# A change to a kernel

A Trainium2 kernel in Tile for eight cores. Each change is traced through the code before it is run; then its result is given, and at the end why.

## The reference

~~~python
import jax, jax.numpy as jnp
from jax import lax
import numpy as np
D_MODEL = 1024
BATCH = 1
SEQ = 512
DEPTH = 1
CHUNK = 64
CONV_W = D_MODEL
CONV_A_K = 3
LRU_W = D_MODEL
LRU_HEADS = 8
LRU_BW = LRU_W // LRU_HEADS
CONV_B_K = 4
LRU_C = 8.0
D_FF = 4 * D_MODEL
N_MOD = 6
N_IN = 3 * CONV_W + 2 * LRU_W + 2 * D_MODEL
EPS = 1e-6
SPLITS = (CONV_W, 2 * CONV_W, 3 * CONV_W, 3 * CONV_W + LRU_W,
          3 * CONV_W + 2 * LRU_W, 3 * CONV_W + 2 * LRU_W + D_MODEL)
kernel_name = "hybrid_shortconv_rglru_sandwich_adaln"
def rms_norm(x, g):
    xf = x.astype(jnp.float32)
    y = xf * lax.rsqrt(jnp.mean(xf * xf, axis=-1, keepdims=True) + EPS)
    return (y * g.astype(jnp.float32)).astype(x.dtype)
def causal_dwconv(x, w, b):
    k_w = w.shape[0]
    s = x.shape[1]
    xp = jnp.pad(x, ((0, 0), (k_w - 1, 0), (0, 0)))
    y = b
    for k in range(k_w):
        y = y + xp[:, k:k + s, :] * w[k]
    return y
def block_diag_linear(x, w, b):
    bsz, s, _ = x.shape
    xh = x.reshape(bsz, s, LRU_HEADS, LRU_BW)
    y = jnp.einsum("bshi,hij->bshj", xh, w).reshape(bsz, s, LRU_W)
    return y + b
def _lin_combine(left, right):
    a1, b1 = left
    a2, b2 = right
    return a1 * a2, a2 * b1 + b2
def chunked_linear_scan(a, b):
    bsz, s, w = a.shape
    n = s // CHUNK
    a_c = a.reshape(bsz, n, CHUNK, w)
    b_c = b.reshape(bsz, n, CHUNK, w)
    a_cum, h_loc = lax.associative_scan(_lin_combine, (a_c, b_c), axis=2)
    def step(h_prev, inp):
        a_k, h_k = inp
        h_full = h_k + a_k * h_prev[:, None, :]
        return h_full[:, -1, :], h_full
    h0 = jnp.zeros((bsz, w), a.dtype)
    _, hs = lax.scan(step, h0, (jnp.swapaxes(a_cum, 0, 1), jnp.swapaxes(h_loc, 0, 1)))
    return jnp.swapaxes(hs, 0, 1).reshape(bsz, s, w)
def rg_lru(x, w_r, b_r, w_i, b_i, lam):
    xf = x.astype(jnp.float32)
    r = jax.nn.sigmoid(block_diag_linear(xf, w_r.astype(jnp.float32), b_r.astype(jnp.float32)))
    i = jax.nn.sigmoid(block_diag_linear(xf, w_i.astype(jnp.float32), b_i.astype(jnp.float32)))
    log_a = -LRU_C * r * jax.nn.softplus(-lam.astype(jnp.float32))
    a = jnp.exp(log_a)
    mult = jnp.sqrt(-jnp.expm1(2.0 * log_a))
    h = chunked_linear_scan(a, mult * (i * xf))
    return h.astype(x.dtype)
def hybrid_mixer(h, w_in, conv_a_w, conv_a_b, w_a_out, conv_b_w, conv_b_b,
                 w_gate_r, b_gate_r, w_gate_i, b_gate_i, lru_lambda, w_b_out, w_o):
    proj = h @ w_in
    b_a, c_a, v_a, x_b, g_b, u_a, u_b = jnp.split(proj, SPLITS, axis=-1)
    y_a = b_a * causal_dwconv(c_a * v_a, conv_a_w, conv_a_b)
    x_b = causal_dwconv(x_b, conv_b_w, conv_b_b)
    y_b = rg_lru(x_b, w_gate_r, b_gate_r, w_gate_i, b_gate_i, lru_lambda) * jax.nn.gelu(g_b)
    m = jax.nn.sigmoid(u_a) * (y_a @ w_a_out) + jax.nn.sigmoid(u_b) * (y_b @ w_b_out)
    return m @ w_o
def sq_relu_mlp(h, w_up, w_down):
    return jnp.square(jax.nn.relu(h @ w_up)) @ w_down
def setup_float32(seed: int = 0) -> dict:
    key = jax.random.key(0)
    ks = jax.random.split(key, 24)
    L, D = DEPTH, D_MODEL
    f32 = jnp.float32
    def nrm(k, shape, scale):
        return jax.random.normal(k, shape, f32) * scale
    u = jax.random.uniform(ks[15], (L, LRU_W), f32, 0.9, 0.999)
    return {
        "x": nrm(ks[0], (BATCH, SEQ, D), 1.0),
        "c": nrm(ks[1], (BATCH, D), 1.0),
        "w_mod": nrm(ks[2], (L, D, N_MOD * D), 0.5 * D ** -0.5),
        "b_mod": nrm(ks[3], (L, N_MOD * D), 0.02),
        "g_pre_mix": 1.0 + nrm(ks[4], (L, D), 0.02),
        "g_post_mix": 1.0 + nrm(ks[5], (L, D), 0.02),
        "w_in": nrm(ks[6], (L, D, N_IN), D ** -0.5),
        "conv_a_w": nrm(ks[7], (L, CONV_A_K, CONV_W), CONV_A_K ** -0.5),
        "conv_a_b": nrm(ks[8], (L, CONV_W), 0.02),
        "w_a_out": nrm(ks[9], (L, CONV_W, D), CONV_W ** -0.5),
        "conv_b_w": nrm(ks[10], (L, CONV_B_K, LRU_W), CONV_B_K ** -0.5),
        "conv_b_b": nrm(ks[11], (L, LRU_W), 0.02),
        "w_gate_r": nrm(ks[12], (L, LRU_HEADS, LRU_BW, LRU_BW), LRU_BW ** -0.5),
        "b_gate_r": nrm(ks[13], (L, LRU_W), 0.02),
        "w_gate_i": nrm(ks[14], (L, LRU_HEADS, LRU_BW, LRU_BW), LRU_BW ** -0.5),
        "b_gate_i": nrm(ks[16], (L, LRU_W), 0.02),
        "lru_lambda": jnp.log(u) - jnp.log1p(-u),
        "w_b_out": nrm(ks[17], (L, LRU_W, D), LRU_W ** -0.5),
        "w_o": nrm(ks[18], (L, D, D), D ** -0.5),
        "g_pre_mlp": 1.0 + nrm(ks[19], (L, D), 0.02),
        "g_post_mlp": 1.0 + nrm(ks[20], (L, D), 0.02),
        "w_mlp_up": nrm(ks[21], (L, D, D_FF), D ** -0.5),
        "w_mlp_down": nrm(ks[22], (L, D_FF, D), D_FF ** -0.5),
    }
def reference_float32(x, c, w_mod, b_mod, g_pre_mix, g_post_mix, w_in, conv_a_w, conv_a_b,
              w_a_out, conv_b_w, conv_b_b, w_gate_r, b_gate_r, w_gate_i, b_gate_i,
              lru_lambda, w_b_out, w_o, g_pre_mlp, g_post_mlp, w_mlp_up, w_mlp_down):
    c_act = jax.nn.silu(c)
    for l in range(DEPTH):
        mod = (c_act @ w_mod[l] + b_mod[l])[:, None, :]
        sh_m, sc_m, gt_m, sh_f, sc_f, gt_f = jnp.split(mod, N_MOD, axis=-1)
        h = rms_norm(x, g_pre_mix[l]) * (1.0 + sc_m) + sh_m
        y = hybrid_mixer(h, w_in[l], conv_a_w[l], conv_a_b[l], w_a_out[l],
                         conv_b_w[l], conv_b_b[l], w_gate_r[l], b_gate_r[l],
                         w_gate_i[l], b_gate_i[l], lru_lambda[l], w_b_out[l], w_o[l])
        x = x + gt_m * rms_norm(y, g_post_mix[l])
        h = rms_norm(x, g_pre_mlp[l]) * (1.0 + sc_f) + sh_f
        y = sq_relu_mlp(h, w_mlp_up[l], w_mlp_down[l])
        x = x + gt_f * rms_norm(y, g_post_mlp[l])
    return x
_drawn_inputs = setup_float32
def setup_float32(seed=0):
    import zlib
    import numpy as np
    out = dict(_drawn_inputs(seed))
    spreads = {}
    factors = {'g_pre_mix': 5.911,
     'g_post_mix': 8.0,
     'conv_a_b': 64.0,
     'conv_b_b': 64.0,
     'b_gate_r': 200.0,
     'b_gate_i': 200.0,
     'g_pre_mlp': 28.139,
     'g_post_mlp': 104.964}
    for name, (base, spread) in spreads.items():
        noise = np.random.default_rng([zlib.crc32(name.encode()), seed]).standard_normal(out[name].shape)
        drawn = base * np.exp(spread * noise) if base else spread * noise
        out[name] = __import__('jax').numpy.asarray(drawn.astype(out[name].dtype))
    for name, factor in factors.items():
        out[name] = (out[name] * factor).astype(out[name].dtype)
    return out
def setup_inputs():
    return {k: jnp.asarray(v).astype(jnp.bfloat16) for k, v in setup_float32(0).items()}
def reference(**inputs):
    out = reference_float32(**{k: v.astype(jnp.float32) for k, v in inputs.items()})
    return jax.tree.map(lambda v: v.astype(jnp.bfloat16), out)
~~~

## The kernel

This version passes the check below.

~~~python
from concourse import mybir
import concourse.bass as bass
from concourse.libnrt import PhysicalAddress, get_dma_mask_from_physical, logical_to_physical_core_id
from concourse.masks import make_identity
AX = ("core_a", "core_b", "hbm")
ACT = mybir.ActivationFunctionType
ALU = mybir.AluOpType
GROUPS = [list(range(8))]
def input_shard_spec():
    last2 = (None, AX)
    return {
        "c": (None, AX),
        "w_mod": (None, AX, None),
        "conv_a_w": (None, None, AX),
        "conv_a_b": last2,
        "conv_b_w": (None, None, AX),
        "conv_b_b": last2,
        "w_gate_r": (None, AX, None, None),
        "b_gate_r": last2,
        "w_gate_i": (None, AX, None, None),
        "b_gate_i": last2,
        "lru_lambda": last2,
        "w_a_out": (None, None, AX),
        "w_b_out": (None, None, AX),
        "w_mlp_up": (None, None, AX),
        "w_mlp_down": (None, AX, None),
    }
def kernel(tc, ins, outs):
    nc = tc.nc
    bf = mybir.dt.bfloat16
    f32 = mybir.dt.float32
    P = 128
    D = 1024
    S = 512
    K = 8
    T = 64
    EPS = 1e-6
    with tc.sbuf_pool(name="sb", bufs=1) as sb, tc.psum_pool(name="ps", bufs=8) as ps:
        def st(shape, dt, name, tag=None):
            return sb.tile(shape, dt, name=name, tag=tag or name)
        def bank(name, shape=None, dt=f32):
            return ps.tile(shape or [P, S], dt, name=name, tag="bank")
        held = {
            "modA": ("ya0", "ya1", "yb0", "yb1", "modB", "m0", "m1", "modC", "h20", "h21"),
            "m1": ("modD", "dn00", "dn01", "dn10"),
            "h21": ("dn11", "out0", "out1"),
        }
        def exchange(name, dst, src, sems=1, behind=None, **kw):
            with tc.collective(replica_groups=GROUPS, shared_outs=[dst], sems=sems, stream=name) as cc:
                r = cc.sems[0]
                inc = cc.remote_dma_broadcast_einops(dst, src, remote_sem=r, **kw)
                trigger = [one for one in nc.cur_bb.bb.instructions if "Trigger" in type(one).__name__][-1]
                cc.wait_inc(r, inc, acquire=[dst])
            if behind is not None:
                tc.add_manual_dep(trigger, behind.name,
                                  mybir.DependencyInfo(mybir.DependencyClass.NoSync, mybir.DependencyReason.SCHED_ONLY),
                                  reason="the later chunk's partial sums first")
            for other in held.pop(name, ()):
                tc.hold_ready_signals(GROUPS, trigger, stream=other)
            return trigger
        def gather(name, dst, src):
            with tc.collective(replica_groups=GROUPS, shared_outs=[dst], sems=1, stream=name) as cc:
                r = cc.sems[0]
                for arm in tc.SwitchCoreId([mybir.EngineType.Pool]):
                    rank = arm.logical % 8
                    base = arm.logical - rank
                    cores = [logical_to_physical_core_id(base + q, arm.node_id_4) for q in range(8)]
                    masks = [get_dma_mask_from_physical(q, cores[0]) for q in cores]
                    root = PhysicalAddress.from_phys(cores[0], node_id=arm.node_id_4)
                    cc.remote_dma(dst[:, rank, :], src, remote_sem=r, pid=root.pnc, routing_id=root.rid, dma_engine_mask=masks[rank])
                    if rank == 0:
                        cc.wait_inc(r, sum(bin(m).count("1") for m in masks), acquire=[dst])
        def after(load, producer):
            tc.add_manual_dep(load.ins, producer.ins.name,
                              mybir.DependencyInfo(mybir.DependencyClass.Sync, mybir.DependencyReason.DATA),
                              reason="load paced behind an exchange")
        with tc.manual_schedule(engines={mybir.EngineType.PE}):
            def order(later, earlier, reason):
                tc.add_manual_dep(later.ins, earlier.ins.name,
                                  mybir.DependencyInfo(mybir.DependencyClass.NoSync, mybir.DependencyReason.SCHED_ONLY),
                                  reason=reason)
            table = {"load": None, "since": []}
            def act_tables(name):
                load = nc.scalar.preload_act_table_set(name)
                for one in table["since"]:
                    order(load, one, "table set still in use")
                table["load"], table["since"] = load, []
            def act(*args, **kw):
                one = nc.scalar.activation(*args, **kw)
                order(one, table["load"], "table set")
                table["since"].append(one)
                return one
            last_load = [None]
            def load(out, in_, gate=None):
                one = nc.sync.dma_start(out=out, in_=in_)
                if last_load[0] is not None:
                    order(one, last_load[0], "load order")
                last_load[0] = one
                if gate is not None:
                    after(one, gate)
                return one
            LNEXP, GELUTANH = "natural_log_exp_and_others", "gelu_apprx_tanh_and_others"
            xt = st([P, 4, D], bf, "xt", "gath")
            def load_x(i):
                load(xt[:, i, :], ins["x"][0][i * P:(i + 1) * P, :])
            act_tables(LNEXP)
            load_x(0)
            cT = st([P, 1], bf, "cT")
            with tc.high_priority():
                nc.gpsimd.dma_start(out=cT[:], in_=ins["c"][0].rearrange("(p j) -> p j", j=1))
            wma = st([P, 2048], bf, "wma")
            load(wma[:], ins["w_mod"][0][:, 0:2048])
            for i in range(1, 4):
                load_x(i)
            pid = nc.sync.partition_id()
            ident = st([P, P], bf, "ident")
            with tc.high_priority():
                make_identity(nc, ident[:])
            w_in = ins["w_in"][0].rearrange("(k p) (s c) -> p k s c", p=P, s=7)
            seg_w = {}
            def load_seg(s, gate=None):
                w = st([P, K, P], bf, f"win{s}")
                seg_w[s] = w
                return load(w[:], w_in[:, :, s, bass.ds(pid * P, P)], gate)
            BA, CA, VA, XB, GB, UA, UB = range(7)
            load_seg(XB)
            class Rows:
                def __init__(self, name, items, gate=None):
                    self.tile = st([P, P], bf, name)
                    self.pos = {}
                    self.name = name
                    pos = 0
                    nc.vector.memset(self.tile[:], 0.0)
                    for item, n, eng in items:
                        src = ins[item][0]
                        src = src if len(src.shape) == 2 else src.rearrange("(t q) -> t q", q=P)
                        row = (load if eng is nc.sync else eng.dma_start)(self.tile[pos:pos + n, :], src)
                        if gate is not None:
                            after(row, gate)
                        self.pos[item] = pos
                        pos += n
                def columns(self):
                    pv = bank(self.name + "_ps", [P, P], bf)
                    nc.tensor.transpose(pv[:], self.tile[:], ident[:])
                    self.cols = st([P, P], f32, self.name + "_cols")
                    self.copied = nc.vector.tensor_copy(self.cols[:], pv[:])
                def __call__(self, item, i=0, n=1):
                    o = self.pos[item] + i
                    return self.cols[:, o:o + n]
            ra = Rows("ra", [("b_mod", 48, nc.scalar), ("g_pre_mix", 8, nc.scalar)])
            ones = st([P, P], bf, "ones")
            nc.vector.memset(ones[:], 1.0)
            epst = st([P, 1], f32, "epst")
            nc.vector.memset(epst[:], EPS)
            tiny = st([P, 1], f32, "tiny")
            nc.vector.memset(tiny[:], 1e-18)
            xb = st([P, S + 3], bf, "xb")
            nc.vector.memset(xb[:, 0:3], 0.0)
            cva = st([P, S + 2], bf, "cva")
            nc.vector.memset(cva[:, 0:2], 0.0)
            filler = st([P, S], bf, "filler")
            nc.vector.memset(filler[:], 0.5)
            o_last = st([P, 8, 256], bf, "o_last")
            Z = 257
            spread = [st([P, 4 * Z], bf, f"spread{i}") for i in range(3)]
            def spots(tile, lo, hi):
                return tile[:].rearrange("p (q z) -> p q z", z=Z)[:, lo:hi, 0:256].rearrange("p q (a t w) -> p q a t w", a=2, w=4)[:, :, :, :, 0]
            ce = st([P, 1], f32, "ce")
            act(ce[:], cT[:], ACT.Exp, scale=-1.0)
            cd = st([P, 1], f32, "cd")
            nc.vector.tensor_scalar_add(cd[:], ce[:], 1.0)
            nc.vector.reciprocal(cd[:], cd[:])
            cact = st([P, 1], bf, "cact")
            nc.vector.tensor_mul(cact[:], cd[:], cT[:])
            mod = st([P, 48], f32, "mod")
            def mod_part(w, n, name):
                pm = bank(name + "_ps", [P, n])
                for t in range(n):
                    nc.tensor.matmul(pm[:, t:t + 1], w[:, t * P:(t + 1) * P], cact[:], start=True, stop=True)
                mine = st([P, n], f32, name + "_mine")
                sent = nc.vector.tensor_copy(mine[:], pm[:])
                got = st([P, 8, n], f32, name + "_got")
                exchange(name, got[:], mine[:], sems=16 if name == "modA" else 1, repeat="R p f -> S p R f")
                return got, sent
            def mod_sum(got, lo, n):
                first = nc.vector.tensor_reduce(mod[:, lo:lo + n], got[:].rearrange("p r f -> p f r"), axis=mybir.AxisListType.X, op=ALU.add)
                nc.vector.tensor_add(mod[:, lo:lo + n], mod[:, lo:lo + n], ra("b_mod", lo, n))
                return first
            scratch = bank("scratch")
            def warm(n):
                for _ in range(n):
                    nc.tensor.matmul(scratch[:], filler[:, 0:P], filler[:], start=True, stop=True)
            xn = st([P, 4, D], bf, "xn")
            ssx = st([P, 4, 2], f32, "ssx")
            rsx = st([P, 4], f32, "rsx")
            junk = st([P, D], bf, "junk")
            junk2 = st([P, D], bf, "junk2")
            pxT = [bank(f"pxT{j}", [P, 2, S], bf) for j in range(4)]
            done = {}
            def x_tile(i):
                F = 512
                ttr = nc.vector.tensor_tensor_reduce(out=junk2[:, F:], in0=xt[:, i, F:], in1=xt[:, i, F:], scale=1.0 / D, scalar=EPS, op0=ALU.mult,
                                               op1=ALU.add, accum_out=ssx[:, i, 1:2])
                if i == 1:
                    order(ttr, modA_sent, "modulation first")
                    order(ttr, ra.copied, "modulation first")
                sq = act(junk[:, 0:F], xt[:, i, 0:F], ACT.Square, accum_out=ssx[:, i, 0:1])
                if i >= 2:
                    order(sq, done[i - 1][0], "one tile after another")
                if i == 2:
                    order(sq, done[i - 1][1], "one tile after another")
                if i == 3:
                    order(ttr, done[1][2], "one tile after another")
                ln = act(rsx[:, i:i + 1], ssx[:, i, 0:1], ACT.Ln, bias=ssx[:, i, 1:2], scale=1.0 / D)
                ex = act(rsx[:, i:i + 1], rsx[:, i:i + 1], ACT.Exp, scale=-0.5)
                norm = nc.vector.tensor_scalar(xn[:, i, :], xt[:, i, :], rsx[:, i:i + 1], None, op0=ALU.mult)
                done[i] = (ln, ex, norm)
                for k in range(K):
                    nc.tensor.transpose(pxT[k // 2][:, k % 2, i * P:(i + 1) * P], xn[:, i, k * P:(k + 1) * P], ident[:])
                return norm
            ra.columns()
            rb = Rows("rb", [("conv_b_w", 4, nc.sync), ("conv_b_b", 1, nc.sync), ("lru_lambda", 1, nc.sync),
                             ("b_gate_r", 1, nc.sync), ("b_gate_i", 1, nc.sync)])
            with tc.high_priority():
                gotA, modA_sent = mod_part(wma, 16, "modA")
            wgr = st([P, P], bf, "wgr")
            wgi = st([P, P], bf, "wgi")
            load_seg(GB, modA_sent)
            load(wgr[:], ins["w_gate_r"][0, 0])
            load(wgi[:], ins["w_gate_i"][0, 0])
            va_load = load_seg(CA)
            for s in (VA, BA, UA, UB):
                load_seg(s)
            xs = st([T, D], bf, "xs")
            C = T // 2
            for h in range(2):
                load(xs[h * C:(h + 1) * C, :], ins["x"][0][bass.ds(pid * C + h * 256, C), :])
            wao = st([P, K, P], bf, "wao")
            load(wao[:], ins["w_a_out"][0].rearrange("(p k) c -> p k c", k=K))
            wbo = st([P, K, P], bf, "wbo")
            load(wbo[:], ins["w_b_out"][0].rearrange("(p k) c -> p k c", k=K))
            wo = st([P, K, D], bf, "wo")
            wup = st([P, K, 512], bf, "wup")
            wo_src = ins["w_o"][0].rearrange("(k p) c -> p k c", p=P)
            def load_wo(i, gate=None):
                load(wo[:, 2 * i:2 * i + 2], wo_src[:, 2 * i:2 * i + 2], gate)
            wmod_part = {}
            def load_mod(name, lo, n, gate=None):
                w = st([P, n * P], bf, name)
                load(w[:], ins["w_mod"][0][:, lo * P:(lo + n) * P], gate)
                wmod_part[name] = w
            load_mod("wmB", 16, 8)
            load_wo(0)
            x_tile(0)
            rc = Rows("rc", [("conv_a_w", 3, nc.gpsimd), ("conv_a_b", 1, nc.gpsimd), ("g_post_mix", 8, nc.gpsimd),
                             ("g_pre_mlp", 8, nc.gpsimd), ("g_post_mlp", 8, nc.gpsimd)], modA_sent)
            warm(5)
            for one in spread:
                nc.gpsimd.memset(one[:], 0.0)
            x_tile(1)
            vx = x_tile(2)
            after(va_load, vx)
            with tc.high_priority():
                mod_sum(gotA, 0, 16)
                g1 = st([P, K], f32, "g1")
                g1_done = nc.vector.scalar_tensor_tensor(g1[:], mod[:, 8:16], 1.0, ra("g_pre_mix", 0, 8), op0=ALU.add, op1=ALU.mult)
            hT = st([P, K, S], bf, "hT")
            def make_h():
                for k in range(K):
                    src = pxT[k // 2][:, k % 2, :]
                    if k in (2, 3, 6):
                        act(hT[:, k, :], src, ACT.Identity, bias=mod[:, k:k + 1], scale=g1[:, k:k + 1])
                    else:
                        nc.vector.tensor_scalar(hT[:, k, :], src, g1[:, k:k + 1], mod[:, k:k + 1], op0=ALU.mult, op1=ALU.add)
            x_tile(3)
            rb.columns()
            order(rb.copied, g1_done, "input first")
            make_h()
            KS = (0, 2, 1, 3, 4, 5, 6, 7)
            def proj(s, p=None, ks=KS):
                p = p or bank(f"proj{s}")
                for k in ks:
                    nc.tensor.matmul(p[:], seg_w[s][:, k, :], hT[:, k, :], start=k == KS[0], stop=k == KS[-1])
                return p
            pxb = proj(XB)
            nc.vector.tensor_copy(xb[:, 3:], pxb[:])
            diag_b = st([P, 4, P], bf, "diag_b")
            for t in range(4):
                dg = (nc.vector if t % 2 else nc.gpsimd).tensor_scalar_mul(diag_b[:, t, :], ident[:], rb("conv_b_w", t))
            lab = st([P, 1], f32, "lab")
            act(lab[:], rb("lru_lambda"), ACT.Abs)
            act(lab[:], lab[:], ACT.Exp, scale=-1.0)
            act(lab[:], lab[:], ACT.Ln, bias=1.0)
            lmx = st([P, 1], f32, "lmx")
            nc.gpsimd.tensor_scalar(lmx[:], rb("lru_lambda"), -1.0, 0.0, op0=ALU.mult, op1=ALU.max)
            csn = st([P, 1], f32, "csn")
            nc.gpsimd.tensor_add(csn[:], lab[:], lmx[:])
            nc.gpsimd.tensor_scalar_mul(csn[:], csn[:], -2.0)
            bgh = st([P, 2], f32, "bgh")
            nc.gpsimd.tensor_scalar_mul(bgh[:], rb("b_gate_r", 0, 2), 0.5)
            nc.gpsimd.memset(o_last[:], 0.0)
            act_tables(GELUTANH)
            pgb = proj(GB, ks=KS[0:3])
            pcb = bank("pcb")
            for t in range(4):
                nc.tensor.matmul(pcb[:], diag_b[:, t, :], xb[:, t:t + S], start=t == 0, stop=t == 3)
            xc = st([P, S], bf, "xc")
            act(xc[:], pcb[:], ACT.Identity, bias=rb("conv_b_b"))
            proj(GB, pgb, KS[3:8])
            pgr = bank("pgr")
            nc.tensor.matmul(pgr[:], wgr[:], xc[:], start=True, stop=True)
            pgi = bank("pgi")
            nc.tensor.matmul(pgi[:], wgi[:], xc[:], start=True, stop=True)
            tr = st([P, S], f32, "tr")
            act(tr[:], pgr[:], ACT.Tanh, bias=bgh[:, 0:1], scale=0.5)
            tn = st([P, S], f32, "tn")
            act(tn[:], tr[:], ACT.Tanh, bias=csn[:], scale=csn[:])
            ti = st([P, S], bf, "ti")
            act(ti[:], pgi[:], ACT.Tanh, bias=bgh[:, 1:2], scale=0.5)
            gg = st([P, S], bf, "gg")
            act(gg[:], pgb[:], ACT.Gelu_apprx_tanh)
            act_tables(LNEXP)
            u = st([P, S], f32, "u")
            nc.vector.tensor_scalar(u[:], tn[:], -1.0, 1.0, op0=ALU.mult, op1=ALU.add)
            ix = st([P, S], f32, "ix")
            nc.vector.scalar_tensor_tensor(ix[:], ti[:], 1.0, xc[:], op0=ALU.add, op1=ALU.mult)
            a = st([P, S], f32, "a")
            nc.vector.reciprocal(u[:], u[:])
            nc.vector.tensor_scalar(a[:], u[:], 2.0, -1.0, op0=ALU.mult, op1=ALU.add)
            ixu = st([P, S], bf, "ixu")
            ixu_done = nc.vector.tensor_mul(ixu[:], ix[:], u[:])
            H = S // 2
            HALF = [slice(h * H, (h + 1) * H) for h in range(2)]
            lm = st([P, S], f32, "lm")
            mul = st([P, S], bf, "mul")
            for c in HALF:
                act(lm[:, c], tn[:, c], ACT.Ln, scale=-1.0, bias=tiny[:])
                act(mul[:, c], lm[:, c], ACT.Exp, scale=0.5)
            act_tables(GELUTANH)
            bb = st([P, S], bf, "bb")
            hs = st([P, S], f32, "hs")
            yb = st([P, S], bf, "yb")
            def branch_b(h):
                c = HALF[h]
                nc.vector.tensor_mul(bb[:, c], mul[:, c], ixu[:, c])
                nc.vector.tensor_tensor_scan(hs[:, c], a[:, c], bb[:, c], 0.0 if h == 0 else hs[:, H - 1:H], op0=ALU.mult, op1=ALU.add)
                done = nc.vector.tensor_mul(yb[:, c], hs[:, c], gg[:, c])
                t = st([P, K, H], bf, f"yb_all{h}")
                exchange(f"yb{h}", t[:], yb[:, c], repeat="R (q k) f -> S (R q) k f", sizes={"k": K})
                return t, done
            pca = proj(CA)
            ca = st([P, S], bf, "ca")
            order(nc.vector.tensor_copy(ca[:], pca[:]), ixu_done, "scan first")
            rc.columns()
            diag = st([P, 3, P], bf, "diag")
            for t in range(3):
                nc.gpsimd.tensor_scalar_mul(diag[:, t, :], ident[:], rc("conv_a_w", t))
            pva = proj(VA)
            yb_all = [None, None]
            yb_all[0], yb0_done = branch_b(0)
            order(nc.vector.tensor_mul(cva[:, 2:], pva[:], ca[:]), yb0_done, "scan first")
            yb_all[1], yb1_done = branch_b(1)
            pba = proj(BA)
            ba = st([P, S], bf, "ba")
            act(ba[:], pba[:], ACT.Copy)
            pcv = bank("pcv")
            for t in range(3):
                nc.tensor.matmul(pcv[:], diag[:, t, :], cva[:, t:t + S], start=t == 0, stop=t == 2)
            ya = st([P, S], bf, "ya")
            ya_all = []
            for h in range(2):
                ya_done = nc.vector.scalar_tensor_tensor(ya[:, HALF[h]], pcv[:, HALF[h]], rc("conv_a_b"), ba[:, HALF[h]], op0=ALU.add, op1=ALU.mult)
                if h == 1:
                    order(ya_done, yb0_done, "halves in turn")
                t = st([P, K, H], bf, f"ya_all{h}")
                exchange(f"ya{h}", t[:], ya[:, HALF[h]], repeat="R (q k) f -> S (R q) k f", sizes={"k": K})
                ya_all.append(t)
            def proj_half(s, h):
                p = bank(f"proj{s}{h}", [P, H])
                for k in range(K):
                    nc.tensor.matmul(p[:], seg_w[s][:, k, :], hT[:, k, HALF[h]], start=k == 0, stop=k == K - 1)
                return p
            def mix_b(h, su):
                pb = bank(f"pb{h}", [P, H])
                for k in range(K):
                    nc.tensor.matmul(pb[:], wbo[:, k, :], yb_all[h][:, k, :], start=k == 0, stop=k == K - 1)
                mb = st([P, H], bf, f"mb{h}")
                nc.vector.tensor_mul(mb[:], pb[:], su[:])
                return mb
            def mix_a_mm(h, pa, ks):
                for k in ks:
                    nc.tensor.matmul(pa[:], wao[:, k, :], ya_all[h][:, k, :], start=k == 0, stop=k == K - 1)
            def mix_a(h, pa, su, mb):
                ma = st([P, H], bf, f"ma{h}")
                nc.vector.tensor_mul(ma[:], pa[:], su[:])
                mm = st([P, 8, C], bf, f"mm{h}")
                done = nc.vector.tensor_add(mm[:].rearrange("p s t -> p (s t)"), ma[:], mb[:])
                t = st([P, 8, C], bf, f"m_in{h}")
                exchange(f"m{h}", t[:], mm[:], rearrange="R p S t -> S p R t")
                return t, done
            def over_k(a):
                return a.unsqueeze(1).to_broadcast([P, K, C])
            def over_t(a):
                return a.unsqueeze(2).to_broadcast([P, K, C])
            m_in = [None, None]
            load_wo(1)
            load_wo(2)
            def gate(s, h):
                pu = proj_half(s, h)
                tu = st([P, H], bf, f"tu{s}{h}")
                act(tu[:], pu[:], ACT.Tanh, scale=0.5)
                su = st([P, H], bf, f"su{s}{h}")
                nc.vector.tensor_scalar(su[:], tu[:], 0.5, 0.5, op0=ALU.mult, op1=ALU.add)
                return su
            sua0 = gate(UA, 0)
            sub0 = gate(UB, 0)
            pxo = bank("pxo", [P, K, T], bf)
            for k in range(K):
                nc.tensor.transpose(pxo[:, k, :], xs[:, k * P:(k + 1) * P], ident[0:T, 0:T])
            xT = st([P, 2, K, C], bf, "xT")
            nc.vector.tensor_copy(xT[:].rearrange("p h k t -> p k h t"), pxo[:].rearrange("p k (h t) -> p k h t", h=2))
            gotB, modB_sent = mod_part(wmod_part["wmB"], 8, "modB")
            sua1 = gate(UA, 1)
            mb0 = mix_b(0, sub0)
            load_wo(3, modB_sent)
            pa0 = bank("pa0", [P, H])
            mix_a_mm(0, pa0, range(K))
            m_in[0], m0_done = mix_a(0, pa0, sua0, mb0)
            load_mod("wmC", 24, 16, m0_done)
            def load_up(i, gate=None):
                load(wup[:, 2 * i:2 * i + 2], ins["w_mlp_up"][0].rearrange("(k p) c -> p k c", p=P)[:, 2 * i:2 * i + 2], gate)
            load_up(0)
            load_up(1)
            sub1 = gate(UB, 1)
            act_tables(LNEXP)
            mb1 = mix_b(1, sub1)
            order(mod_sum(gotB, 16, 8), m0_done, "mixer first")
            ggm = st([P, K], f32, "ggm")
            nc.vector.tensor_mul(ggm[:], mod[:, 16:24], rc("g_post_mix", 0, 8))
            ggm_b = st([P, K, C], bf, "ggm_b")
            nc.vector.tensor_copy(ggm_b[:], over_t(ggm[:]))
            def out_proj(py, h, ks):
                for k in ks:
                    for d in range(K):
                        nc.tensor.matmul(py[:, d, :], wo[:, k, d * P:(d + 1) * P], m_in[h][:, k, :], start=k == 0 and d == 0, stop=k == K - 1 and d == K - 1)
            def sum_sq(sq, name):
                pss = bank(name + "_ss", [P, C])
                for k in range(K):
                    nc.tensor.matmul(pss[:], ones[:], sq[:, k, :], start=k == 0, stop=k == K - 1)
                return pss
            def rstd(pss, name):
                ln = st([P, C], f32, name + "_ln")
                act(ln[:], pss[:], ACT.Ln, bias=epst[:], scale=1.0 / D)
                rs = st([P, C], bf, name + "_rs")
                act(rs[:], ln[:], ACT.Exp, scale=-0.5)
                return rs
            def norm_a(h, py):
                sq2 = st([P, K, C], bf, f"sq2{h}")
                act(sq2[:], py[:], ACT.Square)
                yg = st([P, K, C], bf, f"yg{h}")
                nc.vector.tensor_mul(yg[:], py[:], ggm_b[:])
                return sq2, yg
            def norm_b(h, pss, yg):
                rs2 = rstd(pss, f"n2{h}")
                t2 = st([P, K, C], bf, f"t2{h}")
                nc.vector.tensor_mul(t2[:], yg[:], over_k(rs2[:]))
                x1 = st([P, K, C], bf, f"x1{h}")
                nc.vector.tensor_add(x1[:], t2[:], xT[:, h])
                sq3 = st([P, K, C], bf, f"sq3{h}")
                act(sq3[:], x1[:], ACT.Square)
                return x1, sq3
            def norm_c(h, pss, x1):
                xg = st([P, K, C], bf, f"xg{h}")
                nc.vector.tensor_mul(xg[:], x1[:], g2_b[:])
                rs3 = rstd(pss, f"n3{h}")
                t3 = st([P, K, C], bf, f"t3{h}")
                nc.vector.tensor_mul(t3[:], xg[:], over_k(rs3[:]))
                h2 = st([P, K, C], bf, f"h2{h}")
                done = nc.vector.tensor_add(h2[:], t3[:], sh_b[:])
                t = st([P, 8, K, C], bf, f"h2_all{h}")
                exchange(f"h2{h}", t[:], h2[:], repeat="R p k t -> S p R k t")
                return t, done
            py = [bank(f"py{h}", [P, K, C]) for h in range(2)]
            out_proj(py[0], 0, range(8))
            with tc.high_priority():
                sq2_0, yg_0 = norm_a(0, py[0])
            pa1 = bank("pa1", [P, H])
            mix_a_mm(1, pa1, range(3))
            ss2_0 = sum_sq(sq2_0, "n20")
            gotC, modC_sent = mod_part(wmod_part["wmC"], 16, "modC")
            load_up(2, modC_sent)
            load_up(3)
            mix_a_mm(1, pa1, range(3, K))
            m_in[1], m1_done = mix_a(1, pa1, sua1, mb1)
            with tc.high_priority():
                x1_0, sq3_0 = norm_b(0, ss2_0, yg_0)
            mod_sum(gotC, 24, 16)
            g2 = st([P, K], f32, "g2")
            nc.vector.scalar_tensor_tensor(g2[:], mod[:, 32:40], 1.0, rc("g_pre_mlp", 0, 8), op0=ALU.add, op1=ALU.mult)
            g2_b = st([P, K, C], bf, "g2_b")
            nc.vector.tensor_copy(g2_b[:], over_t(g2[:]))
            sh_b = st([P, K, C], bf, "sh_b")
            nc.vector.tensor_copy(sh_b[:], over_t(mod[:, 24:32]))
            ss3_0 = sum_sq(sq3_0, "n30")
            with tc.high_priority():
                h2_0, h2_done = norm_c(0, ss3_0, x1_0)
            h2_all = [h2_0]
            out_proj(py[1], 1, range(8))
            load_mod("wmD", 40, 8, h2_done)
            wdn = st([P, 4, D], bf, "wdn", "gath")
            for i in range(2):
                load(wdn[:, 2 * i:2 * i + 2], ins["w_mlp_down"][0].rearrange("(k p) c -> p k c", p=P)[:, 2 * i:2 * i + 2])
            sq2_1, yg_1 = norm_a(1, py[1])
            ss2_1 = sum_sq(sq2_1, "n21")
            x1_1, sq3_1 = norm_b(1, ss2_1, yg_1)
            warm(2)
            N = 8 * C
            hid = [st([P, 4, N], bf, f"hid{c}") for c in range(2)]
            part = [[st([P, 8, 4, C], bf, f"part{c}{j}") for j in range(2)] for c in range(2)]
            parts = [[st([P, 8, 4, C], bf, f"parts{c}{j}") for j in range(2)] for c in range(2)]
            def up(c, f):
                p = bank(f"pup{c}{f}", [P, N])
                for k in range(K):
                    nc.tensor.matmul(p[:], wup[:, k, f * P:(f + 1) * P], h2_all[c][:, :, k, :], start=k == 0, stop=k == K - 1)
                r = st([P, N], f32, f"rl{f}")
                act(r[:], p[:], ACT.Relu)
                nc.vector.tensor_mul(hid[c][:, f, :], r[:], p[:])
            def down(c, d, p=None, fs=range(4)):
                p = p or bank(f"pdn{c}{d}", [P, 2, N])
                for e in range(2):
                    for f in fs:
                        nc.tensor.matmul(p[:, e, :], wdn[:, f, (d + e) * P:(d + e + 1) * P], hid[c][:, f, :], start=e == 0 and f == 0, stop=e == 1 and f == 3)
                if fs[-1] == 3:
                    src = p[:].rearrange("p e (s t) -> p s e t", t=C)
                    dst = part[c][d // 4][:, :, d % 4:d % 4 + 2, :]
                    if d % 4:
                        nc.vector.tensor_copy(dst, src)
                    else:
                        act(dst, src, ACT.Copy)
                return p
            def down1(c, d):
                p = bank(f"pdn{c}{d}", [P, N])
                for f in range(4):
                    nc.tensor.matmul(p[:], wdn[:, f, d * P:(d + 1) * P], hid[c][:, f, :], start=f == 0, stop=f == 3)
                src = p[:].rearrange("p (s t) -> p s t", t=C)
                dst = part[c][d // 4][:, :, d % 4, :]
                if d % 2:
                    act(dst, src, ACT.Copy)
                else:
                    nc.vector.tensor_copy(dst, src)
            def send(c, j):
                return exchange(f"dn{c}{j}", parts[c][j][:], part[c][j][:], rearrange="R p S k t -> S p R k t")
            sq4s = st([P, 2, K, 2 * C, 4], bf, "sq4s", "hT")
            sq4 = [sq4s[:, c, :, 0:C, :] for c in range(2)]
            def tail_reduce(c, j):
                py2 = bank(f"py2{c}{j}", [P, 4, C])
                for r in range(8):
                    nc.tensor.matmul(py2[:].rearrange("p k t -> p (k t)"), ident[:], parts[c][j][:, r].rearrange("p k t -> p (k t)"), start=r == 0, stop=r == 7)
                act(sq4[c][:, 4 * j:4 * j + 4], py2[:].unsqueeze(3).to_broadcast([P, 4, C, 4]), ACT.Square)
                nc.vector.tensor_copy(spots(spread[c], 2 * j, 2 * j + 2), py2[:].rearrange("p (q a) t -> p q a t", a=2))
            def quarters(out, tile, rhs):
                for k in range(K):
                    nc.tensor.matmul(out[:, k % 2, :], tile[:, k * P:(k + 1) * P], rhs(k), start=k == 0, stop=k == K - 1)
            def tail_out(c):
                pss = bank(f"ss4{c}", [P, 1])
                for k in range(K):
                    nc.tensor.matmul(pss[:], sq4[c][:, k].rearrange("p t w -> p (t w)"), ones[:, 0:1], start=k == 0, stop=k == K - 1)
                po = bank(f"po{c}", [P, 2, P])
                quarters(po, spread[c], lambda k: dgf[:, k, :])
                ln = st([P, 1], f32, f"ln4{c}")
                act(ln[:], pss[:], ACT.Ln, bias=epst[:], scale=1.0 / D)
                rs = st([P, 1], f32, f"rs4{c}")
                act(rs[:], ln[:], ACT.Exp, scale=-0.5)
                of = st([P, 256], bf, f"of{c}")
                return po, rs, of
            def tail_send(c, po, rs, of):
                nc.vector.scalar_tensor_tensor(of[:], po[:].rearrange("p a b -> p (a b)"), rs[:], x1t[c][:], op0=ALU.mult, op1=ALU.add)
                ov = outs[0][0].rearrange("(c r t) (q e) -> c (t q) r e", c=2, t=C, q=4)
                if c == 0:
                    o_all = st([P, 8, 256], bf, "o_all0")
                    exchange("out0", o_all[:], of[:], behind=last_sent, repeat="R p f -> S p R f")
                else:
                    o_all = o_last
                    gather("out1", o_all[:], of[:])
                nc.sync.dma_start(out=ov[c], in_=o_all[:])
            up(0, 0)
            up(0, 1)
            ss3_1 = sum_sq(sq3_1, "n31")
            h2_all.append(norm_c(1, ss3_1, x1_1)[0])
            up(0, 2)
            up(0, 3)
            x1 = [x1_0, x1_1]
            x1t = []
            for c in range(2):
                p = bank(f"x1t_ps{c}", [P, 2, P])
                nc.gpsimd.tensor_copy(spots(spread[2], 0, 4), x1[c][:].rearrange("p (q a) t -> p q a t", a=2))
                quarters(p, spread[2], lambda k: ident[:])
                t = st([P, 256], bf, f"x1t{c}")
                nc.vector.tensor_copy(t[:], p[:].rearrange("p a b -> p (a b)"))
                x1t.append(t)
            gotD, _ = mod_part(wmod_part["wmD"], 8, "modD")
            mod_sum(gotD, 40, 8)
            ggf = st([P, K], f32, "ggf")
            nc.vector.tensor_mul(ggf[:], mod[:, 40:48], rc("g_post_mlp", 0, 8))
            dgf = st([P, K, P], bf, "dgf", "win0")
            for k in range(K):
                act(dgf[:, k, :], ident[:], ACT.Copy, scale=ggf[:, k:k + 1])
            down(0, 0)
            down(0, 2)
            send(0, 0)
            up(1, 0)
            down(0, 4)
            down(0, 6)
            send(0, 1)
            for f in range(1, 4):
                up(1, f)
            tail_reduce(0, 0)
            p0 = down(1, 0, None, range(3))
            p2 = down(1, 2, None, range(3))
            down(1, 0, p0, range(3, 4))
            down(1, 2, p2, range(3, 4))
            send(1, 0)
            tail_reduce(0, 1)
            down(1, 4)
            to = tail_out(0)
            down1(1, 6)
            down1(1, 7)
            last_sent = send(1, 1)
            tail_send(0, *to)
            warm(2)
            tail_reduce(1, 0)
            warm(4)
            tail_reduce(1, 1)
            tail_send(1, *tail_out(1))
~~~

## The check

Each version is built for the chip and then run in the instruction-level simulator with its race detector on. The run must end, and the outputs must be finite and agree with the reference within bounds. A version can fail by a data race, a semaphore race, a deadlock, NaN or inf, wrong values, a read of memory that it has not written, or a refusal by the build. The simulator fills memory that was never written with NaN and refuses most reads of bytes that still belong to an earlier tile. Tile gives a tile its slot at its first write; tiles of one tag take their slots in the order in which the code first writes them, while other ready work may be reordered; a deadlock over slots is found when the kernel is built.

## Change 1, to the kernel above

~~~diff
--- before.py
+++ after.py
@@ -286,7 +286,7 @@
             nc.vector.tensor_copy(xb[:, 3:], pxb[:])
             diag_b = st([P, 4, P], bf, "diag_b")
             for t in range(4):
-                dg = (nc.vector if t % 2 else nc.gpsimd).tensor_scalar_mul(diag_b[:, t, :], ident[:], rb("conv_b_w", t))
+                dg = nc.vector.tensor_scalar_mul(diag_b[:, t, :], ident[:], rb("conv_b_w", t))
             lab = st([P, 1], f32, "lab")
             act(lab[:], rb("lru_lambda"), ACT.Abs)
             act(lab[:], lab[:], ACT.Exp, scale=-1.0)
@@ -298,7 +298,6 @@
             nc.gpsimd.tensor_scalar_mul(csn[:], csn[:], -2.0)
             bgh = st([P, 2], f32, "bgh")
             nc.gpsimd.tensor_scalar_mul(bgh[:], rb("b_gate_r", 0, 2), 0.5)
-            nc.gpsimd.memset(o_last[:], 0.0)
             act_tables(GELUTANH)
             pgb = proj(GB, ks=KS[0:3])
             pcb = bank("pcb")
@@ -306,11 +305,12 @@
                 nc.tensor.matmul(pcb[:], diag_b[:, t, :], xb[:, t:t + S], start=t == 0, stop=t == 3)
             xc = st([P, S], bf, "xc")
             act(xc[:], pcb[:], ACT.Identity, bias=rb("conv_b_b"))
-            proj(GB, pgb, KS[3:8])
+            proj(GB, pgb, KS[3:5])
             pgr = bank("pgr")
             nc.tensor.matmul(pgr[:], wgr[:], xc[:], start=True, stop=True)
             pgi = bank("pgi")
             nc.tensor.matmul(pgi[:], wgi[:], xc[:], start=True, stop=True)
+            proj(GB, pgb, KS[5:8])
             tr = st([P, S], f32, "tr")
             act(tr[:], pgr[:], ACT.Tanh, bias=bgh[:, 0:1], scale=0.5)
             tn = st([P, S], f32, "tn")
@@ -320,29 +320,30 @@
             gg = st([P, S], bf, "gg")
             act(gg[:], pgb[:], ACT.Gelu_apprx_tanh)
             act_tables(LNEXP)
-            u = st([P, S], f32, "u")
-            nc.vector.tensor_scalar(u[:], tn[:], -1.0, 1.0, op0=ALU.mult, op1=ALU.add)
-            ix = st([P, S], f32, "ix")
-            nc.vector.scalar_tensor_tensor(ix[:], ti[:], 1.0, xc[:], op0=ALU.add, op1=ALU.mult)
+            ix = st([P, S], bf, "ix")
+            ix_done = nc.vector.scalar_tensor_tensor(ix[:], ti[:], 1.0, xc[:], op0=ALU.add, op1=ALU.mult)
             a = st([P, S], f32, "a")
-            nc.vector.reciprocal(u[:], u[:])
-            nc.vector.tensor_scalar(a[:], u[:], 2.0, -1.0, op0=ALU.mult, op1=ALU.add)
-            ixu = st([P, S], bf, "ixu")
-            ixu_done = nc.vector.tensor_mul(ixu[:], ix[:], u[:])
+            csn2 = st([P, 1], f32, "csn2")
+            csn2_done = nc.gpsimd.tensor_scalar_mul(csn2[:], csn[:], 2.0)
+            order(nc.gpsimd.memset(o_last[:], 0.0), csn2_done, "small columns first")
             H = S // 2
             HALF = [slice(h * H, (h + 1) * H) for h in range(2)]
             lm = st([P, S], f32, "lm")
             mul = st([P, S], bf, "mul")
             for c in HALF:
+                one = act(a[:, c], tr[:, c], ACT.Exp, scale=csn2[:], bias=csn2[:])
+                if c.start:
+                    order(one, mul_done, "halves in turn")
                 act(lm[:, c], tn[:, c], ACT.Ln, scale=-1.0, bias=tiny[:])
-                act(mul[:, c], lm[:, c], ACT.Exp, scale=0.5)
+                mul_done = act(mul[:, c], lm[:, c], ACT.Exp, scale=0.5)
             act_tables(GELUTANH)
             bb = st([P, S], bf, "bb")
             hs = st([P, S], f32, "hs")
             yb = st([P, S], bf, "yb")
             def branch_b(h):
                 c = HALF[h]
-                nc.vector.tensor_mul(bb[:, c], mul[:, c], ixu[:, c])
+                nc.vector.scalar_tensor_tensor(bb[:, c], a[:, c], 1.0, ix[:, c], op0=ALU.add, op1=ALU.mult)
+                nc.vector.tensor_mul(bb[:, c], mul[:, c], bb[:, c])
                 nc.vector.tensor_tensor_scan(hs[:, c], a[:, c], bb[:, c], 0.0 if h == 0 else hs[:, H - 1:H], op0=ALU.mult, op1=ALU.add)
                 done = nc.vector.tensor_mul(yb[:, c], hs[:, c], gg[:, c])
                 t = st([P, K, H], bf, f"yb_all{h}")
@@ -350,7 +351,7 @@
                 return t, done
             pca = proj(CA)
             ca = st([P, S], bf, "ca")
-            order(nc.vector.tensor_copy(ca[:], pca[:]), ixu_done, "scan first")
+            order(nc.vector.tensor_copy(ca[:], pca[:]), ix_done, "scan first")
             rc.columns()
             diag = st([P, 3, P], bf, "diag")
             for t in range(3):
~~~

### Trace

1. Hunks in order.
 - `diag_b`: all four slices written by `nc.vector`, none by `nc.gpsimd`.
 - `nc.gpsimd.memset(o_last[:], 0.0)`: leaves its place after `bgh`.
 - `proj(GB, pgb, ...)`: `KS[3:8]` split into `KS[3:5]` and `KS[5:8]`, with the `pgr` and `pgi` matmuls between; PSUM tag `bank`.
 - Tiles `u` and `ixu` go; `ix` becomes bf16; `csn2` [128,1] f32 is new; the `o_last` memset returns behind `csn2_done`.
 - `a` is now written per half by ScalarE `Exp` with `csn2` as scale and bias; a new order uses `mul_done`.
 - `branch_b`: `bb` is built by two VectorE instructions from `a`, `ix` and `mul`.
 - The `ca` copy is ordered behind `ix_done` instead of `ixu_done`.

2. `diag_b`. Each slice t in 0..3 reads `ident` and column `rb("conv_b_w", t)`, and writes 128 bf16 columns. The conv matmuls read `diag_b[:, t, :]` after it, a tracked read of a tile. One SBUF tensor plus a [P,1] scalar is legal on VectorE. The engine moves, the bytes do not.

3. PE order and the accumulation in `pgb`. KS = (0,2,1,3,4,5,6,7). The pieces are KS[0:3] = 0,2,1, KS[3:5] = 3,4 and KS[5:8] = 5,6,7. `start=k == KS[0]` fires at k=0 once; `stop=k == KS[-1]` fires at k=7 once. All eight k occur once. Does a matmul with start in `pgr` or `pgi` clear the bits of `pgb`? The Trainium skill's PSUM page confines the clearing to the bank that holds the output; each [128,512] f32 tile is 2048 bytes, a whole bank, and live tiles have their own slots. The open sum survives.

4. Slots. While `pgb` is open the live banks are `scratch` (used to the end by `warm`), `pgb`, `pcb`, `pgr`, `pgi`, and at most a late release such as `pxb`. The four `pxT` tiles are last read in `make_h`, before the XB projection can finish. That is about six of eight, and nothing that frees `pcb` or `pxb` waits for the end of `pgb`. The sequence of first writes (`pgb`, `pcb`, `pgr`, `pgi`, `pca`) is unchanged. No cycle over slots.

5. `csn2`. `csn` is finished by `nc.gpsimd.tensor_scalar_mul(csn[:], csn[:], -2.0)`; `csn2` doubles it on the same engine, and both are tracked. ScalarE accepts [128,1] pointer scale and bias. `tr` has been written whole by the earlier Tanh, so each `tr[:, c]` is written before its read.

6. Orders on ScalarE. First trip, c = 0:256: `c.start` is 0, so `mul_done` is not read; it is bound at the end of that trip. Second and last trip, c = 256:512: `c.start` is 256, and `Exp` on `a` follows the first half's `mul`. Nothing in the first half needs the second, so no circle. `Exp` and `Ln` both belong to `natural_log_exp_and_others`, per the skill's ScalarE page; `act` ties each to the LNEXP load, and the later GELUTANH load follows all in `since`.

7. `o_last`. The memset now follows `csn2_done` on GpSimd. Its remote writes come in `gather("out1", ...)`, at the very end, under a collective with `shared_outs=[dst]`. The tile still has a writer before the `out1` transfer, whose ready signal depends on it. Nothing in the `csn` chain depends on `o_last`, so no circle.

8. `bb`. The first instruction writes `bb[:, c]` from `a[:, c]` and `ix[:, c]`; the second reads and overwrites the same columns in place, element for element. Two SBUF tensor inputs each, both starting at partition 0, one quadrant. The scan reads `a` and `bb`; for h=1 its initial value is `hs[:, 255:256]`, written by h=0. All written first. SBUF shrinks: `u` and `ixu` free 2048 + 1024 bytes and `ix` 1024, against one small column.

9. Values: is `a` right? Let sp = softplus(-lambda). `csn` = -2·sp, `csn2` = -4·sp. r = (1 + tr)/2, so log_a = -8·r·sp = -4·sp·(1 + tr), which is exactly `csn2`·tr + `csn2`. So `a` = exp(log_a), correct.

10. Values: is `bb` right? `tn` = tanh(csn·(1+tr)) = tanh(log_a/2), so -tn = (1-a)/(1+a), and `mul` = sqrt((1-a)/(1+a)). Before: u = 1/(1-tn) = (1+a)/2, since `a` was 2u - 1. Then bb = mul·u·(1+ti)·xc = sqrt(1-a²)·(1+ti)/2·xc = mult·i·x, as the reference has it.
 After: bb = mul·(a+1)·(1+ti)·xc = sqrt(1-a²)·(1+ti)·xc = 2·mult·i·x. With a = 0.6, ti = 0, xc = 1: mul = 0.5; before 0.5·0.8·1 = 0.4; reference 0.8·0.5 = 0.4; after 0.5·1.6·1 = 0.8.

11. Is the half restored elsewhere? `mul` keeps `scale=0.5` in the exponent only, a square root. `ix` still has `ti + 1.0` without a half. The scan starts at 0.0 and is linear in `bb`, so `hs` doubles. `gg` is a plain gelu, `su` is the full sigmoid `0.5*tu + 0.5`, and `wbo` is loaded as given. `yb` leaves twice too large, everywhere.

12. Does the later normalisation hide it? It divides out a common factor of the mixer output, but only branch b is doubled; `ma` is unchanged, so the mixture alters. Rough sizes: h about 6, each projection about 6; y_a = b·conv(c·v) near 6·38, about 230; y_b near 4.5·4.4, about 20. The error in m is then some 8 percent. `g_post_mix` at about 8 makes the normalised mixer a large share of x1, and the MLP term (`g_post_mlp` near 105) carries the distortion into the output, at about ten percent. bf16 rounding is far below that. The exact bound is not printed.

13. Weighing. Orders, slots, tables and operands close: steps 2 to 8. The factor of two in `bb` is certain on every schedule and yields finite numbers. The only reserve is the looseness of the bound, given that branch a dominates. Forecast: the run ends, and the outputs disagree with the reference.

Verdict before the run: it gives wrong values (chance of passing: 8 in 100).

### Result

The version gave wrong values.

~~~text
AssertionError: relative error 9.963224e-02 > 2e-2
assert 0.09963223709505843 < 0.02
~~~

## Trying a fix

Steps 10 and 11 found it: the relative error 9.963224e-02 against 2e-2 is the doubled `bb`, and so `yb`. A factor 0.5 is missing. The in-place product in `branch_b` can supply it exactly, without another instruction or constant tile, and leaves `a` and `mul` alone.

~~~diff
--- before.py
+++ after.py
@@ -344,5 +344,5 @@
                 c = HALF[h]
                 nc.vector.scalar_tensor_tensor(bb[:, c], a[:, c], 1.0, ix[:, c], op0=ALU.add, op1=ALU.mult)
-                nc.vector.tensor_mul(bb[:, c], mul[:, c], bb[:, c])
+                nc.vector.scalar_tensor_tensor(bb[:, c], mul[:, c], 0.5, bb[:, c], op0=ALU.mult, op1=ALU.mult)
                 nc.vector.tensor_tensor_scan(hs[:, c], a[:, c], bb[:, c], 0.0 if h == 0 else hs[:, H - 1:H], op0=ALU.mult, op1=ALU.add)
                 done = nc.vector.tensor_mul(yb[:, c], hs[:, c], gg[:, c])
~~~

The patched line gives (0.5·mul)·((a+1)·ix), the `bb` that the scan had before the change. Halving is exact. Operands, engine, tile and instruction count stay as they are, so no order or slot moves. What remains is the bf16 rounding of `ix` and of the intermediate `bb`, well below one percent each and only on the smaller branch. A second, hidden fault in `a` or in the moved memset is unlikely; the outputs should agree. Chance of passing: 94 in 100.

The patched version passed the check.

The run confirms the arithmetic under the check; the patched version was not run on a chip. The patch cures the fault and adds no order. It keeps every part of the change and gives up only the plain `tensor_mul` form of that product. The scan is linear from 0.0, so the product of `hs` and `gg` that writes `yb` could have carried the half as well.

## Why change 1 failed

The deciding rule is the code's arithmetic against the reference: a rewritten chain has to equal mult·i·x, constant included. Before the change the line `nc.vector.reciprocal(u[:], u[:])` protected it, because that reciprocal carried the half into `ixu`. A chip would compute the same doubled branch, since the half is missing from the instructions themselves: by the Trainium skill's ScalarE page an activation gives func(scale·in + bias), so `a` and `mul` are as in steps 9 and 10, and the two products in `branch_b` hold no half. The failing version was not run there.

The trace in hindsight. Step 10 decided it with one numeric point, and step 11 closed the search for a compensating half; the patched version puts one into the in-place product.

Step 12 estimated about 8 percent in m (20 against 230 gives 8.7) and about ten percent at the output, which the run bears out. The reserve of step 13 about the bound is settled by the message. The sizes in step 12 were estimates, as was the live bank count in step 4.

The patched version keeps the PE split, the slots, the ScalarE orders, the moved `o_last` memset and the in-place `bb`, which bears out steps 2 to 8 under the check, taken together.

To carry over. When an elementwise chain is rewritten with a different intermediate, as here (1+a) in place of u = (1+a)/2, carry the constant factors through to the reference's expression and test one numeric point. A later norm hides a scale error only if it covers the whole normalised sum.
